# A change to a kernel

A Trainium2 kernel in raw Bass. Each change is traced through the code before it is run; then its result is given, and at the end why.

## The inputs

From the reference program:

~~~python
D_MODEL = 1024
BATCH = 1
SEQ = 512
DEPTH = 2
GRID_W = 64
CTX_LEN = 256
N_MOD = 9
D_FF = 2752
EPS = 1e-6
ATTN_HEADS = 4
Q_LORA = 256
KV_LORA = 128
NOPE_DIM = 128
ROPE_DIM = 64
AXIS_FREQS = ROPE_DIM // 4
V_DIM = 128
ATTN_WIDTH = ATTN_HEADS * V_DIM
ROPE_BASE = 10000.0
SM_SCALE = (NOPE_DIM + ROPE_DIM) ** -0.5
Q_BLOCK = 128
MLSTM_HEADS = 4
MLSTM_DH = 128
MLSTM_WIDTH = MLSTM_HEADS * MLSTM_DH
MLSTM_CHUNK = 64
CONV_K = 3
N_GATES = 4 * MLSTM_HEADS
IN_SIZES = (Q_LORA, KV_LORA, ROPE_DIM, 2 * MLSTM_WIDTH, MLSTM_WIDTH, MLSTM_WIDTH, N_GATES)
D_IN = Q_LORA + KV_LORA + ROPE_DIM + 4 * MLSTM_WIDTH + N_GATES
MIX_WIDTH = ATTN_WIDTH + MLSTM_WIDTH
kernel_name = 'hybrid_mla_mlstm_dit_block'
_drawn_inputs = setup_inputs
def setup_inputs(seed: int = 0) -> dict:
    key = jax.random.key(seed)
    ks = jax.random.split(key, 26)
    f32 = jnp.float32
    L, D = DEPTH, D_MODEL
    def nrm(k, shape, fan):
        return jax.random.normal(k, shape, f32) * (fan ** -0.5)
    def gain(k, shape):
        return 1.0 + 0.05 * jax.random.normal(k, shape, f32)
    i_bias = 0.1 * jax.random.normal(ks[20], (L, 2, MLSTM_HEADS), f32)
    f_bias = jnp.linspace(3.0, 6.0, MLSTM_HEADS, dtype=f32) + 0.1 * jax.random.normal(ks[21], (L, 2, MLSTM_HEADS), f32)
    return {
        'x': jax.random.normal(ks[0], (BATCH, SEQ, D), f32),
        'c': jax.random.normal(ks[1], (BATCH, D), f32),
        'ctx': jax.random.normal(ks[2], (BATCH, CTX_LEN, D), f32),
        'c_ctx': jax.random.normal(ks[3], (D,), f32),
        'w_mod': 0.5 * nrm(ks[4], (L, D, N_MOD * D), D),
        'b_mod': 0.02 * jax.random.normal(ks[5], (L, N_MOD * D), f32),
        'norm_pre': gain(ks[6], (L, 3, D)),
        'norm_post': gain(ks[7], (L, 3, D)),
        'ffn_w_gate': nrm(ks[8], (L, 2, D, D_FF), D),
        'ffn_w_up': nrm(ks[9], (L, 2, D, D_FF), D),
        'ffn_w_down': nrm(ks[10], (L, 2, D_FF, D), D_FF),
        'w_in': nrm(ks[11], (L, D, D_IN), D),
        'q_norm': gain(ks[12], (L, Q_LORA)),
        'w_uq': nrm(ks[13], (L, Q_LORA, ATTN_HEADS * (NOPE_DIM + ROPE_DIM)), Q_LORA),
        'kv_norm': gain(ks[14], (L, KV_LORA)),
        'w_ukv': nrm(ks[15], (L, KV_LORA, ATTN_HEADS * (NOPE_DIM + V_DIM)), KV_LORA),
        'attn_out_norm': gain(ks[16], (L, ATTN_WIDTH)),
        'conv_w': nrm(ks[17], (L, CONV_K, 2 * MLSTM_WIDTH), CONV_K),
        'conv_b': 0.02 * jax.random.normal(ks[18], (L, 2 * MLSTM_WIDTH), f32),
        'gate_b': jnp.stack([i_bias, f_bias], axis=2).reshape(L, 4, MLSTM_HEADS),
        'mlstm_norm': gain(ks[19], (L, MLSTM_WIDTH)),
        'w_out': nrm(ks[22], (L, MIX_WIDTH, D), MIX_WIDTH),
    }
def setup_inputs(seed=0):
    import zlib
    import numpy as np
    out = dict(_drawn_inputs(seed))
    spreads = {}
    factors = {'q_norm': 8.0,
     'kv_norm': 3.548,
     'attn_out_norm': 3.681,
     'conv_b': 8.0,
     'mlstm_norm': 3.385}
    for name, (base, spread) in spreads.items():
        noise = np.random.default_rng([zlib.crc32(name.encode()), seed]).standard_normal(out[name].shape)
        drawn = base * np.exp(spread * noise) if base else spread * noise
        out[name] = __import__('jax').numpy.asarray(drawn.astype(out[name].dtype))
    for name, factor in factors.items():
        out[name] = (out[name] * factor).astype(out[name].dtype)
    return out
~~~

## The kernel

This version passes the check below. Parts that the changes do not touch are left out, as marked.

~~~python
from contextlib import ExitStack
import functools
import numpy as np
import concourse.bass as bass
from concourse import mybir
F32 = mybir.dt.float32
F32R = mybir.dt.float32r
ALU = mybir.AluOpType
ACT = mybir.ActivationFunctionType
AX = mybir.AxisListType
P = 128
D = 1024
KD = D // P
SEQ = 512
CTX = 256
T = CTX + SEQ
# ... lines 17 to 19 left out
L = 2
# ... lines 21 to 27 left out
MH, MDH = 4, 128
# ... lines 29 to 43 left out
SLOTS, OWN_SLOTS = 7, 5
# ... lines 45 to 47 left out
RAW, CONV, MODR, MODR0 = 4, 2, 2, 6
HW = 384
# ... lines 50 to 52 left out
C_ID = 0
# ... lines 54 to 68 left out
def constants():
# ... lines 70 to 73 left out
    for m in range(P):
        r = m % ROPE
        base = m - r
        lo = (r // half) % 2 == 0
        src = r + half if lo else r - half
# ... lines 79 to 105 left out
def halves_of(l, sub, post):
    return full_halves(l) if (sub, post) in ((0, 0), (0, 1), (1, 0)) else out_halves(l)
# ... lines 108 to 115 left out
HEAD = 4
# ... lines 117 to 152 left out
def units_before(t): return units_before(t - 1) + tile_units(t - 1) if t > 0 else 0
@functools.cache
def splits_before(t):
    if t <= 0:
        return 0
    in_seven = strassen_tile(t - 1)
    return splits_before(t - 1) + (1 if not in_seven else 0 if (t - 1 - in_seven[0]) % 2 else QUARTERS)
# ... lines 160 to 167 left out
def tile_free(t):
    before = strassen_tile(t - 2)
    if not before:
        return units_before(t - 1)
    t0, G = before
    return units_before(t0) + 1 + max(b for b in range(QUARTERS * G) if operand_slot(G, b) // 2 == (t - t0) % 2)
def unit_of(l, i, n):
    return units_before(mix_tile0(l) + i) + n + 1
def feat_unit(l, f, n):
    if f < HEAD:
        return unit_of(l, HEAD * n + f, 0)
    if f < 12:
        return unit_of(l, QK_TILE + f - HEAD, n)
    i, f0 = (UKN_TILE, 12) if f < 16 else (UQR_TILE, 16) if f < 18 else (UQN_TILE, 18)
    return unit_of(l, i, 2 * (f - f0) + n)
VA_ORDER = [4, 5, 0, 1, 2, 3]
# ... lines 184 to 190 stand in the diff
DOWN_OUT = 2 * KD
def ffn_down0(l, j): return l * (2 * DOWN_FFN + DOWN_OUT) + j * (DOWN_FFN + DOWN_OUT)
def out_down0(l): return l * (2 * DOWN_FFN + DOWN_OUT) + DOWN_FFN
def last_down0(l, sub):
    return out_down0(l) if sub == 1 else ffn_down0(l, sub // 2) + DOWN_FFN - DOWN_OUT
def last_tile0(l, sub):
    return mix_tile0(l) + WOUT_TILE if sub == 1 else ffn_tile0(l, sub // 2) + FFN_TILES - 2 * KD
# ... lines 198 to 219 left out
def first_tile0(l, sub): return mix_tile0(l) if sub == 1 else ffn_tile0(l, sub // 2)
# ... lines 221 to 224 left out
        for sub in range(3):
# ... lines 226 to 232 left out
def pre_event(l, sub, n): return 6 * l + 2 * sub + n
def post_event(l, sub, n): return 6 * l + 2 * sub + n
PAIRS = range(0, KD, 2)
TAIL = {
    "DVE": [("mean", 1, 0), ("down", 0), ("post", 0, 0), ("down", 1), ("post", 0, 2), ("post", 0, 4), ("down", 2),
            ("post", 0, 6), ("down", 3), ("down", 4), ("mean", 0, 0), ("pre", 0, 0), ("down", 5), ("pre", 0, 2),
            ("down", 6), ("pre", 0, 4), ("down", 7), ("pre", 0, 6)],
    "ACT": [("mean", 1, 0), ("hi", 0), ("ysq", 0), ("hi", 1), ("xsq", 0, 0), ("xsq", 0, 2), ("ysq", 1), ("hi", 2),
            ("xsq", 0, 4), ("hi", 3), ("xsq", 0, 6), ("ysq", 2), ("ysq", 3), ("hi", 4), ("mean", 0, 0), ("ysq", 4),
            ("pre", 0, 0), ("hi", 5), ("ysq", 5), ("pre", 0, 2), ("hi", 6), ("ysq", 6), ("pre", 0, 4), ("ysq", 7),
            ("hi", 7), ("pre", 0, 6)],
    "POOL": [("ysq", 0), ("lo", 1), ("xsq", 0, 0), ("xsq", 0, 2), ("ysq", 1), ("xsq", 0, 4), ("xsq", 0, 6), ("ysq", 2),
             ("ysq", 3), ("lo", 4), ("ysq", 4), ("lo", 5), ("ysq", 5), ("lo", 6), ("ysq", 6), ("ysq", 7), ("lo", 7)],
    "PE": {(0, 6): ("mean", 1, 0), (1, 2): ("spread", 1, 0), (5, 3): ("mean", 0, 0), (5, 6): ("spread", 0, 0)},
}
LEAD = {
# ... lines 249 to 255 stand in the diff
FIRST = {
    "DVE": [("pre", 0, 0), ("pre", 0, 2), ("pre", 0, 4), ("root", 1), ("pre", 0, 6), ("pre", 1, 0), ("head", 0),
            ("pre", 1, 2), ("head", 1), ("pre", 1, 4), ("pre", 1, 6), ("head", 2), ("head", 3)],
    "ACT": [("split",), ("pre", 0, 0), ("pre", 0, 2), ("root", 1), ("pre", 0, 4), ("pre", 0, 6), ("pre", 1, 0),
            ("head", 0), ("pre", 1, 2), ("head", 1), ("pre", 1, 4), ("pre", 1, 6), ("head", 2), ("head", 3)],
    "POOL": [("split",)],
    "PE": {(0, 3): ("mean", 0, 1), (0, 7): ("spread", 0, 1)},
}
FIRST_STATS = [s for n in range(2) for s in [("xsq", n, k) for k in PAIRS] + [("mean", 0, n)]]
# ... lines 265 to 280 left out
def norm_orders():
    sq, mean = {}, {}
# ... lines 283 to 293 left out
        for sub in range(3):
# ... lines 295 to 303 left out
ADD_AT = {at: i for i, at in enumerate(at for at in sorted(SQ_AT, key=SQ_AT.get) if at[-1] > 0 and not paired(*at))}
def last_add(l, sub, post, n): return ADD_AT[l, sub, post, n, KD - 1 - 2 * paired(l, sub, post, n, KD - 1)]
# ... lines 306 to 332 left out
N_FEAT = 22
# ... lines 334 to 346 left out
BATCHES = [(0, 3), (3, 6), (6, 8), (8, 10)]
# ... lines 348 to 366 left out
def hybrid_backbone_kernel(nc, x, c, ctx_in, c_ctx, w_mod, b_mod, norm_pre, norm_post, ffn_w_gate, ffn_w_up,
# ... lines 368 to 370 left out
    with stack:
# ... lines 372 to 379 left out
        ps = stack.enter_context(nc.psum_tensor("ps", [P, 8, 512], F32))
# ... lines 381 to 395 left out
        kc = sb("kc", [P, 4])
# ... lines 397 to 401 left out
        sg2, af2 = [scr[:, 0], scr[:, 1]], [scr[:, 2], scr[:, 3]]
# ... lines 403 to 408 left out
        ident = cst[:, C_ID:C_ID + P]
        ones = cst[:, C_ONES:C_ONES + P]
        with ExitStack() as s:
# ... lines 412 to 422 left out
            aT = overlay("aT", [P, SLOTS, 2, T], F32R)
# ... lines 424 to 480 left out
        krg, ckv, cq = qkT[:, 7], qkT[:, 6], qkT[:, 4:6]
# ... lines 482 to 492 left out
        whi_done, wlo_done, unit_done = sem("whi_done"), sem("wlo_done"), sem("unit_done")
        silu_done, amul_done, ahi_done, alo_done, yadd_done = (
            sem(n) for n in ("silu_done", "amul_done", "ahi_done", "alo_done", "yadd_done"))
        mod_step, mod_tr, mod_sum = sem("mod_step"), sem("mod_tr"), sem("mod_sum")
        acc_done, pair_done = sem("acc_done"), sem("pair_done")
        sq_done, stat_mm, std_done, inv_done, rstd_done = (
            sem(n) for n in ("sq_done", "stat_mm", "std_done", "inv_done", "rstd_done"))
        xr_done, hhi_done, hlo_done, yr_done, x_done = (
            sem(n) for n in ("xr_done", "hhi_done", "hlo_done", "yr_done", "x_done"))
# ... lines 502 to 507 left out
        feat_out = sem("feat_out")
# ... lines 509 to 552 left out
        def _(sp):
# ... lines 554 to 699 left out
        def _(pool):
# ... lines 701 to 710 left out
            def next_lo(t, width=KD * P):
                if t + CONV < ALL_TILES and split_by_pool(t + 2):
                    cs, slot = t % 2, (t + 2) % RAW
                    pool.wait_ge(whi_done, splits_before(t + 2) + 1)
                    pool.wait_ge(wlo_done, splits_before(t + 2) + RAW)
                    pool.tensor_tensor(wsp[:, cs, 1, 0:width], raw[:, slot, 0:width],
                                       wsp[:, cs, 0, 0:width].bitcast(F32), ALU.subtract).then_inc(wlo_done, 1)
# ... lines 718 to 751 left out
            def sums_of_weights(l, j, g):
# ... lines 753 to 755 left out
                for i in range(G):
                    tg, tu = t0 + 2 * i, t0 + 2 * i + 1
                    gate, up = raw[:, tg % RAW], raw[:, tu % RAW]
# ... lines 759 to 768 left out
                    if i > 0:
                        pool.wait_ge(wlo_done, before + 6)
                    pool.tensor_tensor(wsum[:, 1], wsum[:, 0], gate[:, 0:W], ALU.subtract).then_inc(wsum_done, 1)
                    if i > 0:
                        pool.wait_ge(wlo_done, before + 7)
                    pool.tensor_tensor(up[:, 0:W], gate[:, 0:W], up[:, 0:W], ALU.subtract).then_inc(wsum_done, 1)
                    pool.wait_ge(wsum_done, s0 + 4 * i + 2)
                    if i > 0:
                        pool.wait_ge(wlo_done, before + 9)
                    pool.tensor_tensor(wsum[:, 2], gate[:, W:2 * W], wsum[:, 1], ALU.subtract).then_inc(wsum_done, 1)
            def steps(which, prev, cur):
                for kind, *at in which:
                    if kind == "split":
                        for t in range(CONV):
                            pool.wait_ge(whi_done, t + 1)
                            pool.tensor_tensor(wsp[:, t, 1], raw[:, t], wsp[:, t, 0].bitcast(F32), ALU.subtract
                                               ).then_inc(wlo_done, 1)
# ... lines 786 to 819 left out
            def carried(l, h):
                lo = 0 if l < L - 1 else CTX
# ... lines 822 to 829 left out
                for d in range(2):
                    pool.tensor_tensor(q[:, d, lo:T], q[:, d, lo:T], qkT[:, h, lo:T], ALU.mult).then_inc(qs_done, 1)
# ... lines 832 to 859 left out
            for l in range(L):
                for sub in range(3):
# ... lines 862 to 870 left out
                    if sub == 1:
                        pool.wait_ge(x_done, KD * (post_event(l, 0, 1) + 1))
# ... lines 873 to 882 left out
        def _(act):
# ... lines 884 to 888 left out
            def w_hi(t, used, width=KD * P):
# ... lines 890 to 892 left out
                if used is not None:
                    act.wait_ge(unit_done, used)
                act.activation(wsp[:, t % 2, 0, 0:width], raw[:, t % RAW, 0:width], ACT.Copy).then_inc(whi_done, 1)
            def operand_hi(t0, G, m):
# ... lines 897 to 899 left out
                gate, up = raw[:, tg % RAW], raw[:, tu % RAW]
# ... lines 901 to 905 left out
                act.wait_ge(unit_done, operand_free(t0, G, m))
                act.activation(wsp[:, (t0 + z // 2) % 2, 0, z % 2 * W:(z % 2 + 1) * W], src, ACT.Copy).then_inc(whi_done, 1)
            def square(l, sub, post, n, k):
# ... lines 909 to 913 left out
                else:
                    act.wait_ge(x_done, KD * (post_event(l, sub, n) - 2) + k + 1)
# ... lines 916 to 924 left out
                else:
                    i = ADD_AT[l, sub, post, n, k]
                    if i >= NSQ:
                        act.wait_ge(acc_done, i - NSQ + 1)
# ... lines 929 to 937 left out
            def high(l, sub, n, k):
                a, w = halves_of(l, sub, 0)[n]
                act.wait_ge(xr_done, KD * pre_event(l, sub, n) + k + 1)
# ... lines 941 to 944 left out
            def next_hi(t, width=KD * P):
                if t + CONV >= ALL_TILES:
                    return
                seven = strassen_tile(t + 2)
                if seven:
                    for m in range(2 * (t + 2 - seven[0]), 2 * (t + 2 - seven[0]) + 2):
                        operand_hi(*seven, m)
                    return
                w_hi(t + 2, tile_free(t + 2), width)
            def steps(which, prev, cur):
                for kind, *at in which:
                    if kind == "hi":
                        k = at[0]
                        next_hi(last_tile0(*prev) + KD + k, last_width(*prev) if k < KD - CONV else KD * P)
                    if kind == "head":
                        next_hi(first_tile0(*cur) + at[0])
                    if kind == "split":
                        for t in range(CONV):
                            w_hi(t, None)
                    if kind == "mean":
# ... lines 965 to 970 stand in the diff
                        a, w = halves_of(*prev, 1)[1]
                        y = yF[:, at[0], a:a + w]
                        act.wait_ge(sq_done, SQ_AT[prev + (1, 1, at[0])] + 1)
                        act.activation(y, y, ACT.Copy, scale=gcol[:, 2, at[0], 0:1]).then_inc(yg_done, 1)
                    if kind == "out":
                        i = at[0]
                        act.wait_ge(otr, i + 1)
                        act.activation(ostage[:, i // 2, (i % 2) * 512:(i % 2 + 1) * 512], ps[:, i], ACT.Copy
                                       ).then_inc(oev, 1)
                    if kind == "xsq":
                        for kk in (at[1], at[1] + 1):
                            square(*cur, 0, at[0], kk)
# ... lines 983 to 988 stand in the diff
                    next_hi(last_tile0(l, sub) + k, last_width(l, sub))
                    if late is not None:
                        late(k)
            def ffn(l, j):
                t0, q0 = ffn_tile0(l, j), ffn_pair0(l, j)
                hv = halves_of(l, 2 * j, 1)
                if (l, j) == (0, 0):
                    act.wait_ge(xev, 2 * KD)
                else:
# ... lines 998 to 1017 stand in the diff
                        act.wait_ge(unit_done, units_before(t) + n + 1)
                        act.wait_ge(amul_done, q + n + 1)
                        act.activation(sg2[n][lo:P, 0:w], ps[0:P - lo, n, 0:w], ACT.Silu).then_inc(silu_done, 1)
                    next_hi(t, down_width(t + 2))
                    for n, (a, w) in enumerate(hv):
                        act.wait_ge(amul_done, q + n + 3)
                        act.activation(aT[lo:P, k, 0, a:a + w], af2[n][lo:P, 0:w], ACT.Copy).then_inc(ahi_done, 1)
                    if not half:
                        next_hi(t + 1, down_width(t + 3))
# ... lines 1027 to 1031 left out
                def input_hi(dst, src, w, n):
                    act.wait_ge(tsum_done, 40 * (2 * l + j) + n)
                    act.activation(dst, src[:, :, 0:w], ACT.Copy).then_inc(thi_done, 1)
                def seven(t0, G, i, g):
# ... lines 1036 to 1046 left out
                    def late_gate(q, c):
                        act.wait_ge(comb_done, 7 * c + 7)
                        act.activation(sg2[1][:, 0:w], sg2[1][:, 0:w], ACT.Silu).then_inc(silu_done, 1)
                    def late_hi(q, i):
                        act.wait_ge(amul_done, q + 4)
                        act.activation(aT[:, i, 0, a1:a1 + w], af2[1][:, 0:w], ACT.Copy).then_inc(ahi_done, 1)
                    act.wait_ge(unit_done, u0 + 1)
                    if c > 0:
                        act.wait_ge(comb_done, 7 * c - 2)
                    act.activation(p1[:, 0:w], ps[:, 0, 0:w], ACT.Copy).then_inc(part_out, 1)
# ... lines 1057 to 1067 left out
                    act.activation(sg2[0][:, 0:w], sg2[0][:, 0:w], ACT.Silu).then_inc(silu_done, 1)
# ... lines 1069 to 1071 left out
                    act.wait_ge(amul_done, q + 3)
                    act.activation(aT[:, i, 0, a0:a0 + w], af2[0][:, 0:w], ACT.Copy).then_inc(ahi_done, 1)
# ... lines 1074 to 1083 left out
                for g, (c0, G) in enumerate(GROUPS):
                    t0 = up_tile0(l, j, g)
                    if g < classical_groups(l, j):
# ... lines 1087 to 1091 left out
                        if g == 0 and has_sevens(l, j):
                            act.wait_ge(x_spilled, 16 * (2 * l + j + 1))
                            act.wait_ge(xr_done, KD * (pre_event(l, 2 * j, 1) + 1))
# ... lines 1095 to 1098 left out
                    if g == last:
# ... lines 1100 to 1103 left out
                        act.wait_ge(unit_done, units_before(last_tile0(l, 2 * j)))
# ... lines 1105 to 1108 left out
                    for s in range(KD):
# ... lines 1110 to 1112 left out
                        if g == classical_groups(l, j) - 1 and s == 1:
                            act.wait_ge(unit_done, units_before(t0))
                            input_hi(hn[:, 0, 0:KD // 2, hv[1][0]:hv[1][0] + w], tS, w, 24)
            def mixer(l):
                t0 = mix_tile0(l)
                fb = 2 * N_FEAT * l
                def hi_after(i):
                    next_hi(t0 + i)
                def evac(f, dst, halves, ns=(0, 1)):
                    for n in ns:
                        a, w = halves[n]
                        act.wait_ge(unit_done, feat_unit(l, f, n))
# ... lines 1125 to 1134 stand in the diff
                    hi_after(HEAD + f)
                act.wait_ge(gb_in, 64 * (l + 1))
                for z, dst in enumerate((rI, rX)):
                    for n, (a, w) in enumerate(fh):
                        act.wait_ge(sel_done, 8 * l + 2 * z + n + 1)
                        act.activation(dst[:, a:a + w], ps[0:GROW, 6 + n, 0:w], ACT.Identity,
                                       bias=gb[0:GROW, z:z + 1]).then_inc(gates_out, 1)
                    evac(2 + z, low[2 + z], fh, (1,))
                    hi_after(HEAD + 2 + z)
                for i, (src, halves) in enumerate(((ckv, fh), (cq[:, 0], oh), (cq[:, 1], oh))):
                    for n, (a, w) in enumerate(halves):
# ... lines 1146 to 1149 left out
                        act.wait_ge(feat_out, fb + 2 * HEAD)
# ... lines 1151 to 1163 left out
                for n in range(KD):
# ... lines 1165 to 1177 left out
                    act.wait_ge(feat_out, fb + 2 * f + 2)
                    lo = halves[0][0]
# ... lines 1180 to 1196 left out
                for i, tt in enumerate(o_tts(l)):
                    act.wait_ge(unit_done, unit_of(l, UKN_TILE - 1, i))
# ... lines 1199 to 1205 left out
                for i, tt in enumerate(VA_ORDER):
                    act.wait_ge(unit_done, unit_of(l, UVA_TILE, i))
                    act.activation(va[:, tt], ps[:, tt], ACT.Copy).then_inc(va_out, 1)
# ... lines 1209 to 1238 left out
                def decay_exp(h):
                    lo = 0 if l < L - 1 else CTX
                    act.wait_ge(dg_done, heads_before(l, h) + 1)
                    act.activation(decay[:, h, :, lo:T], decay[:, h, :, lo:T], ACT.Exp).then_inc(dx_done, 1)
# ... lines 1243 to 1318 left out
            def silu_conv(l, n):
                lo = (out_halves(l) if n < MH else full_halves(l))[0][0]
                act.wait_ge(ctap_done, KD * l + n + 1)
                act.activation(qkT[:, n, lo:T], cv[n % 2][:, lo:T], ACT.Silu).then_inc(conv_done, 1)
# ... lines 1323 to 1326 left out
            act.activation(silc[:, 0], vecB[:, 0, VB_C:VB_C + KD], ACT.Silu).then_inc(silu_done, 1)
            act.activation(silc[:, 1], vecB[:, 0, VB_CC:VB_CC + KD], ACT.Silu).then_inc(silu_done, 1)
# ... lines 1329 to 1353 left out
        def _(dve):
# ... lines 1355 to 1359 left out
            def w_lo(t, width=KD * P):
                dve.wait_ge(whi_done, splits_before(t) + 1)
                dve.tensor_tensor(wsp[:, t % 2, 1, 0:width], raw[:, t % RAW, 0:width],
                                  wsp[:, t % 2, 0, 0:width].bitcast(F32), ALU.subtract).then_inc(wlo_done, 1)
            def operand_lo(t0, G, m):
                i, q = m // QUARTERS, m % QUARTERS
                z, W = operand_slot(G, m), KD // 2 * P
                gate, up = raw[:, (t0 + 2 * i) % RAW], raw[:, (t0 + 2 * i + 1) % RAW]
                src = (gate[:, 0:W], wsum[:, 1], up[:, 0:W], wsum[:, 0], gate[:, W:2 * W], up[:, W:2 * W], wsum[:, 2])[q]
                at = slice(z % 2 * W, (z % 2 + 1) * W)
                dve.wait_ge(whi_done, splits_before(t0) + m + 1)
                dve.tensor_tensor(wsp[:, (t0 + z // 2) % 2, 1, at], src, wsp[:, (t0 + z // 2) % 2, 0, at].bitcast(F32),
                                  ALU.subtract).then_inc(wlo_done, 1)
            def next_lo(t, width=KD * P):
                if t + CONV >= ALL_TILES or split_by_pool(t + 2):
                    return
                seven = strassen_tile(t + 2)
                if seven:
                    for m in range(2 * (t + 2 - seven[0]), 2 * (t + 2 - seven[0]) + 2):
                        operand_lo(*seven, m)
                    return
                if split_by_pool(t + 1):
                    dve.wait_ge(wlo_done, splits_before(t + 2) + RAW)
                w_lo(t + 2, width)
# ... lines 1384 to 1408 left out
            def columns(l, sub, i):
# ... lines 1410 to 1412 left out
                if i < 2 and (l, sub) != (0, 0):
                    dve.wait_ge(hlo_done, KD * pre_event(l, sub, 0))
                if i == 2 and (l, sub) != (0, 0):
                    dve.wait_ge(x_done, KD * post_event(l, sub, 0))
# ... lines 1417 to 1425 left out
            def inv_root(l, sub, post, n):
# ... lines 1427 to 1429 left out
                dve.reciprocal(inv[:, e % 2, 0:nt], ps[:, 6 + e % 2, HW:HW + nt]).then_inc(inv_done, 1)
# ... lines 1431 to 1433 left out
            def pre(l, sub, n, k):
# ... lines 1435 to 1437 left out
                if k == 0:
                    dve.wait_ge(rstd_done, MEAN_AT[l, sub, 0, n] + 1)
                    if (l, sub) != (0, 0):
                        prev = (l, sub - 1) if sub else (l - 1, 2)
                        dve.wait_ge(x_done, KD * (post_event(*prev, n) + 1))
                    if n == 1:
                        dve.wait_ge(hlo_done, KD * p)
                for kk in (k, k + 1):
                    if kk >= 2:
                        dve.wait_ge(hlo_done, KD * p + kk - 1)
# ... lines 1448 to 1451 left out
                    ins.then_inc(xr_done, 1)
                for kk in (k, k + 1):
                    dve.wait_ge(hhi_done, KD * p + kk + 1)
# ... lines 1455 to 1460 left out
            def post_norm(l, sub, n, k):
# ... lines 1462 to 1465 left out
                if k == 0:
# ... lines 1467 to 1471 left out
                    dve.wait_ge(hlo_done, KD * (pre_event(l, sub, 1) + 1 + (n if has_next(after(l, sub)) else 0)))
                    if r > 0:
                        dve.wait_ge(x_done, KD * r)
                for kk in (k, k + 1):
                    if kk >= 2:
                        dve.wait_ge(x_done, KD * r + kk - 1)
                    dve.tensor_tensor(tmp2[kk % 2][:, 0:w], y[:, kk, a:a + w], rstd[:, 0:w], ALU.mult
                                      ).then_inc(yr_done, 1)
                for kk in (k, k + 1):
                    dve.wait_ge(yr_done, KD * r + kk + 1)
# ... lines 1482 to 1485 left out
                    ins.then_inc(x_done, 1)
            def down_evac(unit, dt, hv, n, before):
                a, w = hv[n]
                dve.wait_ge(unit_done, unit)
# ... lines 1490 to 1496 left out
            def steps(which, prev, cur):
                for kind, *at in which:
# ... lines 1499 to 1504 left out
                    if kind == "pair":
                        w = halves_of(*cur, 0)[1][1]
                        dve.wait_ge(sq_done, SQ_AT[cur + (0, 1, KD - 1)] + 1)
# ... lines 1508 to 1517 left out
            def last_evac(l, sub, n, dt, bank):
# ... lines 1519 to 1521 left out
                dve.wait_ge(unit_done, units_before(last_tile0(l, sub)) + KD * n + dt + 1)
# ... lines 1523 to 1526 left out
                    dve.tensor_tensor(dst, src, dst, ALU.add).then_inc(yadd_done, 1)
            def last_pass(l, sub, late=None):
                t0 = last_tile0(l, sub)
                for dt in range(KD):
                    last_evac(l, sub, 0, dt, 4 + dt % 2)
                    next_lo(t0 + dt, last_width(l, sub))
                    if late is not None:
                        late(dt)
# ... lines 1535 to 1559 stand in the diff
                        mod_tiles(u, (e,))
                        if e == 7:
                            summed.append(u)
                def reduce_last():
                    while summed:
                        u = summed.pop()
                        mod_reduce(u, u // MOD_UNITS, u % MOD_UNITS)
                def width_of(t):
# ... lines 1568 to 1576 left out
                def chunk(t, q, k, g, i, half=False):
# ... lines 1578 to 1584 left out
                    up = units_before(t + 1) if not half else units_before(t)
# ... lines 1586 to 1591 left out
                def seven(t0, G, i, g):
# ... lines 1593 to 1603 left out
                    def late_product(q):
                        dve.wait_ge(silu_done, q + 4)
                        dve.tensor_tensor(af2[1][:, 0:w], af2[1][:, 0:w], sg2[1][:, 0:w], ALU.mult).then_inc(amul_done, 1)
                    def active_lo(q, i, n, a):
                        dve.wait_ge(ahi_done, q + n + 1)
# ... lines 1609 to 1617 left out
                    dve.wait_ge(unit_done, u0 + 2)
                    dve.tensor_tensor(p16[:, 0:w], ps[:, 1, 0:w], p1[:, 0:w], ALU.add).then_inc(comb_done, 1)
                    dve.wait_ge(unit_done, u0 + 3)
# ... lines 1621 to 1623 left out
                    dve.wait_ge(unit_done, u0 + 4)
                    dve.wait_ge(comb_done, 7 * c + 2)
                    dve.tensor_tensor(af2[1][:, 0:w], ps[:, 3, 0:w], p167[:, 0:w], ALU.add).then_inc(comb_done, 1)
# ... lines 1627 to 1631 left out
                    dve.wait_ge(unit_done, u0 + 5)
                    dve.tensor_tensor(sg2[0][:, 0:w], ps[:, 4, 0:w], p1[:, 0:w], ALU.add).then_inc(comb_done, 1)
                    dve.wait_ge(unit_done, u0 + 6)
                    dve.tensor_tensor(af2[0][:, 0:w], ps[:, 5, 0:w], p167[:, 0:w], ALU.add).then_inc(comb_done, 1)
                    low(m0 + 9)
                    dve.wait_ge(silu_done, q + 3)
                    dve.wait_ge(comb_done, 7 * c + 6)
                    dve.tensor_tensor(af2[0][:, 0:w], af2[0][:, 0:w], sg2[0][:, 0:w], ALU.mult).then_inc(amul_done, 1)
                    low(m0 + 10)
                    dve.wait_ge(unit_done, u0 + 7)
                    dve.tensor_tensor(sg2[1][:, 0:w], ps[:, 2, 0:w], p16[:, 0:w], ALU.add).then_inc(comb_done, 1)
# ... lines 1643 to 1675 left out
            def mixer(l):
                t0 = mix_tile0(l)
                fb = 2 * N_FEAT * l
# ... lines 1679 to 1711 left out
                for tt in range(NT):
                    dve.wait_ge(unit_done, unit_of(l, QK_TILE - 1, tt))
# ... lines 1714 to 1730 left out
                def gate_rows():
# ... lines 1732 to 1735 left out
                    first, end = m[b, :, 0:1], m[f, :, P - 1:P]
# ... lines 1737 to 1819 left out
                def states(h, b):
                    first, last = BATCHES[b]
# ... lines 1822 to 1865 left out
                def gated(h, z):
                    tts = triples(l)[z]
                    g = otok[:, tts[0]:tts[-1] + 1, h * MDH:(h + 1) * MDH]
                    dve.wait_ge(mo_out, out_no(l, h, z) + 1)
                    link(dve.tensor_tensor(g, g, hh2[:, h % 2, tts[0]:tts[-1] + 1], ALU.mult))
# ... lines 1871 to 1944 left out
            dve.memset(zeroc, 0.0).then_inc(wlo_done, RAW)
            dve.memset(kc[:, 3:4], 0.0).then_inc(amul_done, 2)
            dve.wait_ge(amul_done, 2)
            dve.memset(kc[:, 3:4], 0.0).then_inc(yadd_done, 2)
            dve.wait_ge(yadd_done, 2)
            dve.memset(kc[:, 3:4], 0.0).then_inc(alo_done, 2)
            dve.wait_ge(alo_done, 2)
            dve.memset(kc[:, 3:4], 0.0).then_inc(mod_step, MOD_FREE)
# ... lines 1953 to 1962 left out
            for i in range(2 * KD):
                dve.wait_ge(xtr, i + 1)
                n, k = i // KD, i % KD
                dve.tensor_copy(xT[:, k, n * HW:(n + 1) * HW], ps[:, 2 + i % 4, 0:HW]).then_inc(xev, 1)
# ... lines 1967 to 1993 left out
        def _(pe):
            def three(dst, w, x, first, last):
                pe.matmul(dst, w(0), x(0), start=first, stop=False)
                pe.matmul(dst, w(0), x(1), start=False, stop=False)
                return pe.matmul(dst, w(1), x(0), start=False, stop=last)
            def weight(cs, at, width=P):
                return lambda p: wsp[:, cs, p, at:at + width]
            def mean(l, sub, post, n):
# ... lines 2002 to 2005 left out
                pe.wait_ge(acc_done, last_add(l, sub, post, n) + 1)
# ... lines 2007 to 2015 left out
            def rstd_used(l, sub, post, n):
                if post:
                    pe.wait_ge(yr_done, KD * (post_event(l, sub, n) + 1))
                else:
                    pe.wait_ge(xr_done, KD * (pre_event(l, sub, n) + 1))
            def spread(l, sub, post, n):
# ... lines 2022 to 2024 left out
                for t in range(nt):
                    ins = pe.matmul(ps[:, 6 + e % 2, t * P:(t + 1) * P], inv[:, e % 2, t:t + 1].broadcast_to([P, P]),
                                    ident, start=True, stop=True)
# ... lines 2028 to 2040 left out
            def mod0_turn(u):
# ... lines 2042 to 2044 left out
                pe.transpose(ps[:, 2 + u % 2, 0:P], macc[:, u % 2, 0:P], ident).then_inc(mod_tr, 1)
# ... lines 2046 to 2052 left out
            def normal(p, k, a, w):
                return hn[:, p, k, a:a + w]
# ... lines 2055 to 2058 left out
            def output(bank, cs, G, a, w, x, ready=None, half=False):
# ... lines 2060 to 2069 left out
                ins.then_inc(unit_done, 1)
                if ready is not None:
                    ready(G)
            def last_output(l, sub, n, dt, s, ready=None):
                a, w = halves_of(l, sub, 1)[n]
                pe.wait_ge(wlo_done, splits_before(last_tile0(l, sub) + KD * n + dt) + 1 + RAW)
# ... lines 2076 to 2094 left out
            def active(q, G, n):
                def ready(k):
                    late = {0: 4, G - 2: 2, G - 1: 1} if n == 0 else {G - 1: 0}
                    if k in late:
                        pe.wait_ge(alo_done, q + 2 - late[k])
                return ready
            def head(l, sub, n, k, ready):
                t = first_tile0(l, sub) + HEAD * n + k
# ... lines 2103 to 2108 stand in the diff
                def hook(k):
                    if ready is not None and k < KD:
                        ready(k)
                    if (i, k) in hooks:
                        kind, post, n = hooks[i, k]
                        (mean if kind == "mean" else spread)(*(prev if post else cur), post, n)
                return hook
            def lead(hooks, prev, cur):
                for k in range(HEAD):
                    if k == 2 and cur != (0, 0):
# ... lines 2119 to 2130 left out
            def rows_out(i):
                tt, half = NTC + i // 2, i % 2
                pe.wait_ge(x_done, KD * (post_event(L - 1, 2, 0) + 1))
# ... lines 2134 to 2145 left out
            def token_rows(dt):
                a, w = halves_of(L - 1, 2, 1)[1]
                for i in {3: (0, 1), 4: (2, 3)}.get(dt, ()):
                    pe.wait_ge(x_done, KD * (post_event(L - 1, 1, 1) + 1))
                    pe.wait_ge(alo_done, ffn_pair0(L - 1, 1) + 2 * NCH + 2)
                    if i >= 2:
                        pe.wait_ge(xt_out, i - 1)
                    for m in range(4):
                        ins = pe.transpose(ps[:, 2 * (i % 2), m * P:(m + 1) * P],
                                           xT[:, 4 * (i % 2) + m, a + i // 2 * P:a + (i // 2 + 1) * P], ident)
                    ins.then_inc(xt_tr, 1)
            def ffn(l, j):
# ... lines 2158 to 2167 stand in the diff
                def turn_last():
                    while to_turn:
                        mod_turn(to_turn.pop())
                def chunk(t, q, first, half, g, i):
                    for wi, freed in ((0, silu_done), (1, amul_done))[:1 if half else 2]:
# ... lines 2173 to 2178 stand in the diff
                        mods(g, UP, 2 * i + wi)
                        if g > 0:
                            turn_last()
                def product(t0, G, m, bank, x):
                    z = operand_slot(G, m)
                    pe.wait_ge(wlo_done, splits_before(t0) + m + 1 + RAW)
                    K = KD // 2
                    for k in range(K):
                        ins = three(ps[:, bank, 0:hv[0][1]], weight((t0 + z // 2) % 2, (z % 2 * K + k) * P),
                                    lambda p: x(p, k), k == 0, k == K - 1)
                    ins.then_inc(unit_done, 1)
                def seven(t0, G, i, g):
# ... lines 2191 to 2194 left out
                    if i == 0:
                        pe.wait_ge(amul_done, q + 2)
# ... lines 2197 to 2214 left out
                for g, (c0, G) in enumerate(GROUPS):
# ... lines 2216 to 2227 left out
                    for s in range(KD):
                        pe.wait_ge(wlo_done, splits_before(t0 + s) + 1 + RAW)
# ... lines 2230 to 2239 left out
            def mixer(l):
                t0 = mix_tile0(l)
                fb = 2 * N_FEAT * l
                fh, oh = full_halves(l), out_halves(l)
                def split(i):
                    pe.wait_ge(wlo_done, splits_before(t0 + i) + 1 + RAW)
                    return (t0 + i) % 2
                def feature(f, cs, K, wat, x, halves, step=P):
                    for n, (a, w) in enumerate(halves):
# ... lines 2249 to 2251 left out
                        ins.then_inc(unit_done, 1)
# ... lines 2253 to 2258 left out
                def lat_stat(i, src, halves, first, last):
                    for n, (a, w) in enumerate(halves):
                        pe.wait_ge(lsq_done, 6 * l + 2 * i + n + 1)
                        pe.matmul(ps[:, 6 + n, 0:w], ones, sq2[n][:, 0:w], start=first, stop=last
                                  ).then_inc(lstat_done, 1)
                def token_major(i, j, tts, width, freed):
                    cs = split(i)
                    for tt in tts:
                        if j == 0:
                            freed(tt)
                        for k in range(2):
                            ins = three(ps[:, tt, 0:width], lambda p: hn[:, p, 2 * j + k, tt * P:(tt + 1) * P],
                                        lambda p: wsp[:, cs, p, k * MW:(k + 1) * MW], j == 0 and k == 0,
# ... lines 2272 to 2283 stand in the diff
                pe.wait_ge(feat_out, fb + 2)
                head(l, 1, 1, 3, None)
                pe.wait_ge(gates_out, 4 * l + 4)
                small(2, cst[:, C_KD:C_KD + P], krg, fh)
                def v_free(tt):
                    pe.wait_ge(feat_out, fb + 2 * HEAD)
                    if tt == 3:
                        pe.wait_ge(kro_out, 4 * l + 2)
                        small(3, cst[:, C_KSW:C_KSW + P], krg, fh)
# ... lines 2293 to 2301 left out
                for n in range(KD):
# ... lines 2303 to 2306 left out
                    else:
                        pe.wait_ge(feat_out, fb + 2 * (f - 1))
# ... lines 2309 to 2317 left out
                def o_free(tt):
                    pe.wait_ge(feat_out, fb + 24)
# ... lines 2320 to 2331 left out
                for h in range(HEADS):
                    if h < 2:
                        pe.wait_ge(o_outs, o_before(l) + len([tt for tt in o_tts(l) if tt < 2 * (h + 1)]))
                    else:
                        pe.wait_ge(feat_out, fb + 2 * (12 + h - 1))
                    feature(12 + h, cs, 1, h * P, lambda p, k, a, w: ckn[:, p, a:a + w], fh)
                cs = split(UVA_TILE)
                for tt in VA_ORDER:
                    pe.wait_ge(o_outs, o_before(l) + len(o_tts(l)))
                    pe.wait_ge(feat_out, fb + 2 * (15 if tt in (0, 1) else 16 if tt in (2, 3) else 12))
                    three(ps[:, tt], lambda p: ckn[:, p, tt * P:(tt + 1) * P], weight(cs, 0, HEADS * P), True, True
                          ).then_inc(unit_done, 1)
# ... lines 2344 to 2351 left out
                for h in range(HEADS):
                    pe.wait_ge(feat_out, fb + 2 * (18 + h - 1))
                    feature(18 + h, cs, 2, h * P, lambda p, k, a, w: cqn[:, p, k, a:a + w], oh, HEADS * NOPE)
                    if h < 2:
                        z = h
                        for n, (a, w) in enumerate(oh):
                            pe.wait_ge(feat_out, fb + 2 * (16 + z) + n + 1)
# ... lines 2359 to 2363 left out
                def scores(i):
                    h, tt = items[i]
                    if i < 2:
                        pe.wait_ge(feat_out, fb + 2 * (N_FEAT - 1 + i))
# ... lines 2368 to 2409 left out
                def source_scores(h, p):
                    part, bank = score_parts(l)[p], score_bank(l, h, p)
# ... lines 2412 to 2551 left out
                    lead(lead_steps(l, sub, "PE"), (l, sub - 1) if sub else (l - 1, 2), (l, sub))
                    late = mixer(l) if sub == 1 else ffn(l, sub // 2)
                    last_pass(l, sub, late)
                    tail(tail_steps(l, sub, "PE"), (l, sub), after(l, sub))
# ... lines 2556 to 2573 left out
~~~

## The check

Each version is built for the chip and then run in the instruction-level simulator with its race detector on. The run must end, and the outputs must be finite and agree with the reference within bounds. A version can fail by a data race, a semaphore race, a deadlock, NaN or inf, wrong values, a read of memory that it has not written, or a refusal by the build. The simulator fills memory that was never written with NaN and refuses most reads of bytes that still belong to an earlier tile.

## Change 1, to the kernel above

~~~diff
--- before.py
+++ after.py
@@ -184,7 +184,7 @@
 def feat_seq(f, n): return HEAD * n + f if f < HEAD else 2 * f + n
 def feat_bank(f, n):
     return HEAD_BANKS[n][f] if f < HEAD else 2 * (f % 2) + n
-HEAD_BANKS = [[0, 2, 4, 5], [6, 3, 0, 2]]
+HEAD_BANKS = [[0, 2, 4, 5], [6, 0, 3, 2]]
 OUT_BANKS = [0, 2, 4, 5]
 def ffn_pair0(l, j): return 2 * NCH * (2 * l + j)
 DOWN_FFN = 2 * KD * len(GROUPS)
@@ -249,7 +249,7 @@
     "DVE": [("mean", 1, 1), ("post", 1, 0), ("post", 1, 2), ("post", 1, 4), ("head", 1), ("post", 1, 6), ("pair",),
             ("head", 2), ("mean", 0, 1)] + [("pre", 1, k) for k in PAIRS],
     "ACT": [("mean", 1, 1), ("head", 0), ("xsq", 1, 0), ("xsq", 1, 2), ("head", 1), ("xsq", 1, 4), ("xsq", 1, 6),
-            ("head", 2), ("mean", 0, 1), ("head", 3)] + [("pre", 1, k) for k in PAIRS],
+            ("head", 2), ("mean", 0, 1), ("first",), ("head", 3)] + [("pre", 1, k) for k in PAIRS],
     "POOL": [("head", 0)] + [("xsq", 1, k) for k in PAIRS[:3]] + [("head", 3)],
     "PE": {(0, 5): ("mean", 1, 1), (0, 6): ("spread", 1, 1), (3, 6): ("mean", 0, 1), (3, 8): ("spread", 0, 1)},
 }
@@ -965,6 +965,8 @@
                         root(*(prev if at[0] else cur), *at)
                     if kind == "root":
                         root(*cur, 0, *at)
+                    if kind == "first":
+                        first_out(*cur)
                     if kind == "ysq":
                         square(*prev, 1, 1, at[0])
                     if kind == "gain":
@@ -983,6 +985,19 @@
                     if kind == "pre":
                         for kk in (at[1], at[1] + 1):
                             high(*cur, at[0], kk)
+            def first_out(l, sub):
+                a, w = halves_of(l, sub, 0)[0]
+                src = ps[:, HEAD_BANKS[0][0], 0:w]
+                if sub == 1:
+                    act.wait_ge(yr_done, KD * (post_event(l, 0, 1) + 1))
+                    act.wait_ge(x_done, KD * (post_event(l, 0, 1) + 1))
+                    act.wait_ge(unit_done, feat_unit(l, 0, 0))
+                    act.activation(krg[:, a:a + w], src, ACT.Copy).then_inc(feat_out, 1)
+                    return
+                act.wait_ge(unit_done, units_before(first_tile0(l, sub)) + 1)
+                act.wait_ge(acc_done, last_add(l, sub, 0, 1) + 1)
+                act.wait_ge(amul_done, ffn_pair0(l, sub // 2) + 1)
+                act.activation(sg2[0][:, 0:w], src, ACT.Silu).then_inc(silu_done, 1)
             def last_pass(l, sub, late=None):
                 for k in range(KD):
                     square(l, sub, 1, 0, k)
@@ -998,20 +1013,30 @@
                     act.wait_ge(x_done, KD * (pre_event(l, 2 * j, 1) - 1))
                 if has_sevens(l, j):
                     act.dma_start(spill[:, :, hv[0][0]:T], xT[:, :, hv[0][0]:T]).then_inc(x_spilled, 16)
-                for n, (a, w) in enumerate(hv):
-                    for b in range(2):
-                        t, q = t0 + HEAD * n + 2 * b, q0 + 2 * n + b
-                        act.wait_ge(unit_done, units_before(t) + 1)
-                        act.wait_ge(acc_done, last_add(l, 2 * j, 0, 1) + 1)
-                        act.wait_ge(amul_done, q + 1)
-                        act.activation(sg2[b][:, 0:w], ps[:, HEAD_BANKS[n][2 * b], 0:w], ACT.Silu
-                                       ).then_inc(silu_done, 1)
-                        if n == 1:
-                            next_hi(t)
-                        act.wait_ge(amul_done, q + 3)
-                        act.activation(aT[:, b, 0, a:a + w], af2[b][:, 0:w], ACT.Copy).then_inc(ahi_done, 1)
-                        if n == 1:
-                            next_hi(t + 1)
+                def gated(n, b):
+                    t, q, w = t0 + HEAD * n + 2 * b, q0 + 2 * n + b, hv[n][1]
+                    act.wait_ge(unit_done, units_before(t) + 1)
+                    act.wait_ge(acc_done, last_add(l, 2 * j, 0, 1) + 1)
+                    act.wait_ge(amul_done, q + 1)
+                    act.activation(sg2[b][:, 0:w], ps[:, HEAD_BANKS[n][2 * b], 0:w], ACT.Silu
+                                   ).then_inc(silu_done, 1)
+                def active_hi(n, b):
+                    a, w = hv[n]
+                    act.wait_ge(amul_done, q0 + 2 * n + b + 3)
+                    act.activation(aT[:, b, 0, a:a + w], af2[b][:, 0:w], ACT.Copy).then_inc(ahi_done, 1)
+                if (l, j) == (0, 0):
+                    gated(0, 0)
+                gated(0, 1)
+                active_hi(0, 0)
+                next_hi(t0 + HEAD)
+                active_hi(0, 1)
+                next_hi(t0 + HEAD + 1)
+                gated(1, 0)
+                active_hi(1, 0)
+                gated(1, 1)
+                next_hi(t0 + HEAD + 2)
+                active_hi(1, 1)
+                next_hi(t0 + HEAD + 3)
                 def chunk(t, q, k, half=False):
                     lo = OVER if half else 0
                     for n, (a, w) in enumerate(hv):
@@ -1125,10 +1150,8 @@
                         act.activation(dst[:, a:a + w], ps[:, feat_bank(f, n), 0:w], ACT.Copy).then_inc(feat_out, 1)
                 fh, oh = full_halves(l), out_halves(l)
                 low = (krg, ckv, cq[:, 0], cq[:, 1])
-                act.wait_ge(yr_done, KD * (post_event(l, 0, 1) + 1))
-                act.wait_ge(x_done, KD * (post_event(l, 0, 1) + 1))
                 act.dma_start(spill[:, :, oh[0][0]:T], xT[:, :, oh[0][0]:T]).then_inc(mx_spilled, 16)
-                for f in range(HEAD):
+                for f in range(1, HEAD):
                     evac(f, low[f], fh, (0,))
                 for f in range(2):
                     evac(f, low[f], fh, (1,))
@@ -1535,25 +1558,37 @@
             def ffn(l, j):
                 t0, q0, d0 = ffn_tile0(l, j), ffn_pair0(l, j), ffn_down0(l, j)
                 hv = halves_of(l, 2 * j, 1)
-                def activated(q, b, kc, a, w, bank, up, lo=0):
+                def product(q, b, w, bank, up, lo=0):
                     dve.wait_ge(unit_done, up)
                     dve.wait_ge(silu_done, q + 3)
                     dve.wait_ge(alo_done, q + 1)
                     dve.tensor_tensor(af2[b][lo:P, 0:w], ps[lo:P, bank, 0:w], sg2[b][lo:P, 0:w], ALU.mult
                                       ).then_inc(amul_done, 1)
+                def active_low(q, b, kc, a, w, lo=0):
                     dve.wait_ge(ahi_done, q + 1)
                     low = aT[0:HALF, kc, 0, a:a + w] if lo else aT[:, kc, 1, a:a + w]
                     dve.tensor_tensor(low, af2[b][lo:P, 0:w], aT[lo:P, kc, 0, a:a + w].bitcast(F32), ALU.subtract
                                       ).then_inc(alo_done, 1)
+                def activated(q, b, kc, a, w, bank, up, lo=0):
+                    product(q, b, w, bank, up, lo)
+                    active_low(q, b, kc, a, w, lo)
+                def head_product(n, b):
+                    product(q0 + 2 * n + b, b, hv[n][1], HEAD_BANKS[n][2 * b + 1], units_before(t0 + HEAD * n + 2 * b) + 2)
+                def head_low(n, b):
+                    active_low(q0 + 2 * n + b, b, b, *hv[n])
                 dve.wait_ge(hlo_done, KD * (pre_event(l, 2 * j, 1) + 1))
-                for n, (a, w) in enumerate(hv):
-                    for b in range(2):
-                        t = t0 + HEAD * n + 2 * b
-                        if n == 1:
-                            next_lo(t)
-                        activated(q0 + 2 * n + b, b, b, a, w, HEAD_BANKS[n][2 * b + 1], units_before(t) + 2)
-                        if n == 1:
-                            next_lo(t + 1)
+                head_product(0, 0)
+                head_product(0, 1)
+                head_low(0, 0)
+                next_lo(t0 + HEAD)
+                head_low(0, 1)
+                next_lo(t0 + HEAD + 1)
+                head_product(1, 0)
+                head_low(1, 0)
+                next_lo(t0 + HEAD + 2)
+                head_product(1, 1)
+                head_low(1, 1)
+                next_lo(t0 + HEAD + 3)
                 summed = []
                 def mods(g, phase, step):
                     for u, e in mod_pieces(l, j, g, phase, step):
@@ -2103,6 +2138,25 @@
                 a, w = halves_of(l, sub, 0)[n]
                 pe.wait_ge(wlo_done, splits_before(t) + 1 + RAW)
                 output(HEAD_BANKS[n][k], t % 2, KD, a, w, normal, ready)
+            def warm(bank, count):
+                for _ in range(count):
+                    pe.matmul(ps[:, bank, 0:P], ident, ident, start=True, stop=True)
+            def head_pair(l, sub, n, ready, free):
+                t = first_tile0(l, sub) + HEAD * n
+                a, w = halves_of(l, sub, 0)[n]
+                for k in range(0, KD, 2):
+                    for i in range(2):
+                        if k == 0:
+                            pe.wait_ge(wlo_done, splits_before(t + i) + 1 + RAW)
+                            if i == 1 and free is not None:
+                                pe.wait_ge(*free)
+                        for kk in (k, k + 1):
+                            if i == 0:
+                                ready(kk)
+                            ins = three(ps[:, HEAD_BANKS[n][i], 0:w], weight((t + i) % 2, kk * P),
+                                        lambda p: normal(p, kk, a, w), kk == 0, kk == KD - 1)
+                        if k == KD - 2:
+                            ins.then_inc(unit_done, 1)
             def input_ready(l, sub, n):
                 return lambda k: k < KD and pe.wait_ge(hlo_done, KD * pre_event(l, sub, n) + k + 1)
             def small_steps(hooks, i, prev, cur, ready=None):
@@ -2158,10 +2212,12 @@
                 t0, q0, d0 = ffn_tile0(l, j), ffn_pair0(l, j), ffn_down0(l, j)
                 hv = halves_of(l, 2 * j, 1)
                 assert hv == halves_of(l, 2 * j, 0)
-                for k in range(HEAD):
-                    if k >= 2:
-                        pe.wait_ge(silu_done if k == 2 else amul_done, q0 + 3)
-                    head(l, 2 * j, 1, k, input_ready(l, 2 * j, 1) if k == 0 else None)
+                if (l, j) != (0, 0):
+                    warm(HEAD_BANKS[1][0], 8 if hv[1][1] == HW else 6)
+                head_pair(l, 2 * j, 1, input_ready(l, 2 * j, 1), (silu_done, q0 + 3))
+                head(l, 2 * j, 1, 2, None)
+                pe.wait_ge(amul_done, q0 + 3)
+                head(l, 2 * j, 1, 3, None)
                 to_turn = []
                 def mods(g, phase, step):
                     to_turn.extend(u for u, e in mod_pieces(l, j, g, phase, step) if e == 7)
@@ -2173,6 +2229,8 @@
                         pe.wait_ge(wlo_done, splits_before(t + wi) + 1 + RAW)
                         for n, (a, w) in enumerate(hv):
                             pe.wait_ge(freed, q + 1 + max(n, first))
+                            if g == 0 and (i, wi, n) == (0, 0, 0):
+                                pe.wait_ge(amul_done, q0 + 5)
                             output(2 * wi + n, (t + wi) % 2, KD, a, w, normal)
                         if g == 0:
                             turn_last()
@@ -2272,12 +2330,10 @@
                                         j == 3 and k == 1)
                         if j == 3 or tt == tts[-1]:
                             ins.then_inc(unit_done, 1)
-                head(l, 1, 1, 0, input_ready(l, 1, 1))
-                head(l, 1, 1, 1, None)
+                warm(HEAD_BANKS[1][0], 8)
+                head_pair(l, 1, 1, input_ready(l, 1, 1), (feat_out, fb + 1))
                 pe.wait_ge(feat_out, fb + feat_seq(0, 1) + 1)
-                pe.wait_ge(xr_done, KD * (pre_event(l, 1, 1) + 1))
                 small(0, cst[:, C_SELI:C_SELI + GROW], krg, fh, GROW)
-                pe.wait_ge(feat_out, fb + 1)
                 head(l, 1, 1, 2, None)
                 pe.wait_ge(gates_out, 4 * l + 2)
                 small(1, cst[:, C_SELF:C_SELF + GROW], krg, fh, GROW)
~~~

### Trace

1. Hunks in the diff's order.
 - `HEAD_BANKS[1]` goes from [6, 3, 0, 2] to [6, 0, 3, 2]: PSUM banks of head tiles 1 and 2 in the second half.
 - The ACT list of `LEAD` gains ("first",) after ("mean", 0, 1).
 - `steps` dispatches it to `first_out`, which reads bank 0. It writes `krg` with `feat_out`, or `sg2[0]` with `silu_done`.
 - ACT `ffn` reorders Silu, hi copies and `next_hi`; the first Silu stays only for (0, 0).
 - ACT `mixer` loses two waits and the evacuation f=0, n=0.
 - DVE `ffn` splits `activated` into product and low.
 - PE gains `warm` (bank 6) and `head_pair` (banks 6 and 0 interleaved).
 - PE `ffn` uses both. `chunk` gains `amul_done >= q0 + 5`. PE `mixer` uses both and drops an `xr_done` wait.

2. Bank map. n=0 uses gate/up 0/2 and 4/5. n=1 now uses 6/0 for b=0 and 3/2 for b=1. ACT reads `HEAD_BANKS[n][2 * b]`, DVE reads `HEAD_BANKS[n][2 * b + 1]`, and the mixer reads `feat_bank(f, n)`. PE writes through the same table, so values meet their readers.

3. Does `first_out` keep the counts? In an FFN other than (0,0), `silu_done` starts from q0+2 (two come from `silc`). The early Silu makes q0+3, then `gated(0, 1)` makes q0+4, and n=1 makes q0+5 and q0+6. (0,0) uses `FIRST`, where no "first" stands, and keeps `gated(0, 0)`. In the mixer the early copy makes fb+1; `range(1, HEAD)` gives fb+2 to fb+4; f=0, n=1 gives fb+5 = fb + `feat_seq(0, 1)` + 1. No element is lost or doubled.

4. Can the earlier write to `sg2[0]` or `krg` hit live bytes? The old Silu waited for `unit_done`, `acc_done` and `amul_done`, and all three moved with it. What it also had in front was ACT's own `high` for the pre steps. Those follow `xr_done` but not the last `hlo_done`, so DVE could still be reading both `tmp2` buffers for k=6 and 7 when the old Silu started. A passing kernel with that schedule cannot have `sg2[0]` on `tmp2`. The same holds for `krg`, whose old evacuation waited only for `yr_done`, `x_done` and the unit; both waits moved too. The square sums are finished because ("mean", 0, 1) precedes on ACT and `root` needs that mean. The old `evac` has nothing between its unit wait and its activation, so no wait was lost.

5. Does "first" stall the lead? `mean` at hook (3, 6) stands inside the last lead head, and the ACT mean step needs it, so unit 1 is already done. `acc_done` precedes that mean. DVE's posts precede its mean. `amul_done >= q0 + 1` belongs to the previous FFN. ("head", 3) on ACT then proceeds. No cycle.

6. Is bank 6 free for `warm`? The bank is `6 + e % 2`. The start has two events and each later sub adds four: post 0, pre 0, post 1, pre 1. So pre 1 is in bank 7 and post 1 in bank 6. DVE's post 1 multiply ends with `yr_done`, then `x_done`, then the square, then the add. PE waited in `mean` for `acc_done` of `last_add(..., 0, 1)`, before `warm` in its program. DVE's ("pair",) step follows its last post, and PE waited in `mean` for `pair_done` too, so reads of bank 6 are finished. `ident` is already an fp32 moving operand in `spread`. The later group on bank 6 opens with start=True, which the Trainium skill (PSUM page) states overwrites what it writes, so the dummy values do not survive.

7. `head_pair`. Per k pair, i=0 runs two `three` calls on bank 6 and i=1 two on bank 0. These two open groups are in different banks, and the Trainium skill's PSUM page confines a clear to one bank, so neither erases the other. Trips: k=0 opens both; k=2 and 4 continue; k=6 closes kk=7 and increments i=0 then i=1, which keeps unit order. Input waits run for kk = 0..7 at i=0. Bank 0 is reached after `silu_done >= q0 + 3` or `feat_out >= fb + 1`, the reads of n=0's bank 0. Both weight slots are live; tile t0+6 overwrites slot t0+4 only after that tile's unit.

8. The removed `xr_done` wait protected bank 7 before `small(0)`. The input wait for kk=7 needs `hlo_done` of k=7, which follows `hhi_done` and hence `xr_done` of all eight. It closes.

9. FFN interleaving.
 - ACT: Silu(0,1) needs amul q0+2, already there. hi(0,0) needs q0+3, hi(0,1) q0+4.
 - DVE: product(0,0) needs silu q0+3; product(0,1) needs q0+4 and alo q0+2, the old FFN's last. low(0,0) needs ahi q0+1.
 - ACT `next_hi(t0+4)` needs the t0+4 unit. PE's pair needs only `hlo_done`, Silu(0,0) and weights t0+4 and t0+5, so it finishes.
 - PE tile 6 in bank 3 needs t0+6's low, which DVE does after low(0,0). Bank 3 was formerly written at once as head 1, so it is free. Tile 7 in bank 2 waits amul q0+3, its product.
 - product(1,0) waits silu q0+5 and alo q0+3, so `af2[0]` has been read by both engines.
 - `next_lo(t0+6)` needs ACT's hi after Silu(1,1), whose unit is tile 6. That does not need DVE to go further. product(1,1) then takes tile 7's unit.
 No cycle.

10. Following chunk, q=q0+4. Bank 0 was last read by product(1,0), amul q0+5. Does the new wait fire if the loop does not begin at i=0? The loop header is left out. Without it, the old bank 0 reader was Silu(1,1), so `first` must give silu q0+6. ACT now runs `active_hi(1, 0)`, waiting amul q0+5, before Silu(1,1); q0+6 thus implies the product. Bank 3 (wi=1, n=1) needs Silu(1,1): the wi=0, n=1 trip waited silu q0+6. Bank 2 keeps its amul wait.

11. Mixer. Tile 2 goes to bank 3, free earlier. ACT evacuates (1,1) from bank 0 after the t0+5 unit. `small(0)` needs fb+5, which ACT reaches without it; gates then follow. `v_free` waits for all eight evacuations before banks 0 to 5 are reused. The spill DMA on ACT still follows the `x_done` wait, now in `first_out`.

12. Forecast: every moved access retains an ordering. The riskiest is product(1,0) reading bank 0 against the next gate output; the added `amul_done, q0 + 5` and ACT's order close it. The remaining risk is in omitted lines, such as how `lead_steps` treats the new entry. A pass is expected.

Verdict before the run: it passes the check (chance of passing: 88 in 100).

### Result

The version passed the check. It also gave the right result on a Trainium2 chip.

## Why change 1 passed

A near version failed with a data race:

~~~text
PsumBankConflict: PSUM bank conflict (core 0): Activation READ(ps) and the earlier PE WRITE(ps) both use PSUM bank 5, partitions 0-31, and nothing orders them: the earlier instruction is PE instruction #3383 and engine Activation is only synchronized with PE instructions through #3375.
Prior Instruction I-20031 :  PE Matmult out=[dt.float32@ps_set+2944:[[4096, 128], [1, 128]]] in=[dt.float32@cst_set:[[970, 128], [1, 128]], dt.float32@cst_set:[[970, 128], [1, 128]]] start_tensor_calc=True stop_tensor_calc=True tile_size=(128, 128) tile_position=(0, 0) 
[cut]
~~~

From that version to this one:

~~~diff
--- before.py
+++ after.py
@@ -2141,5 +2141,5 @@
             def warm(bank, count):
                 for _ in range(count):
-                    pe.matmul(ps[:, bank, HW:HW + P], ident, ident, start=True, stop=True)
+                    pe.matmul(ps[:, bank, 0:P], ident, ident, start=True, stop=True)
             def head_pair(l, sub, n, ready, free):
                 t = first_tile0(l, sub) + HEAD * n
@@ -2214,5 +2214,5 @@
                 assert hv == halves_of(l, 2 * j, 0)
                 if (l, j) != (0, 0):
-                    warm(HEAD_BANKS[0][3], 8 if hv[1][1] == HW else 6)
+                    warm(HEAD_BANKS[1][0], 8 if hv[1][1] == HW else 6)
                 head_pair(l, 2 * j, 1, input_ready(l, 2 * j, 1), (silu_done, q0 + 3))
                 head(l, 2 * j, 1, 2, None)
@@ -2331,5 +2331,5 @@
                         if j == 3 or tt == tts[-1]:
                             ins.then_inc(unit_done, 1)
-                warm(HEAD_BANKS[0][3], 8)
+                warm(HEAD_BANKS[1][0], 8)
                 head_pair(l, 1, 1, input_ready(l, 1, 1), (feat_out, fb + 1))
                 pe.wait_ge(feat_out, fb + feat_seq(0, 1) + 1)
~~~

The easiest place to break was the new `warm`. Its matmuls write PSUM and carry no increment, so a reader that waits only for an earlier unit is not ordered with them. `warm(HEAD_BANKS[1][0], ...)` puts them in bank 6. PE passed `acc_done` and `pair_done` of the pre-norm's second half before them. Bank 6's next result is the `head_pair` group, whose `unit_done` increment follows every warm matmul on PE.

The near version used `HEAD_BANKS[0][3]`, bank 5. That bank still held the fourth head tile of the first half. The message's offset 2944 is 5 × 512 + 384, the old `HW:HW + P` columns. PE #3383 lies eight past #3375, matching `warm(..., 8)`. The reader is likely the mixer's `evac(3, low[3], fh, (0,))`, which itself waits only for its unit. Unused columns did not help: the message names the bank and partitions, and the PSUM page says disjoint columns of one bank and quadrant still collide. In the FFN, DVE's `head_product(0, 1)` reads bank 5 and would be equally exposed (not run). In bank 6 the start columns no longer matter; the real group overwrites them with start=True.

The trace in hindsight. The forecast was right. Step 6 decided it: bank 6 has no live reader when `warm` runs. The chip run agrees.

Step 4's list of the old Silu's waits is incomplete, though the three that it names did move. A fourth wait, `x_done` at `KD * (pre_event(l, 2 * j, 1) - 1)`, also stood before the old FFN Silu and did not move. ACT's own squares of the second half cover it, since they wait for `x_done` and stand before ("first",) in its list.

Step 4's view of `tmp2` and `sg2[0]` is inferred from the passing kernel, and step 5 leans on the unprinted `root`. Step 6 guesses who reads bank 6. Step 10 leaves the chunk loop's first trip open. The result supports all of these without pinning the hidden lines. Step 12 ranked bank 0 above the warm matmuls, the place where the near version failed.

To carry over. When dummy matmuls without an increment are added, check that their whole PSUM bank, not only their columns, has no reader still pending from an earlier unit. Then check that the bank's next reader waits on a PE increment issued after them.
